# A change to a kernel

A Trainium2 kernel in raw Bass. Each change is traced through the code before it is run; then its result is given, and at the end why.

## The inputs

From the reference program:

~~~python
D_MODEL = 1024
BATCH = 1
SEQ = 256
DEPTH = 2
HEAD_DIM = 64
MIX_WIDTH = D_MODEL
N_HEADS_A = (MIX_WIDTH // 2) // (2 * HEAD_DIM)
DV_A = 2 * HEAD_DIM
N_HEADS_B = (MIX_WIDTH // 2) // HEAD_DIM
DILATED_PATTERNS = ((128, 1), (512, 4), (2048, 16))
N_HEADS_C = (MIX_WIDTH // 2) // HEAD_DIM
MOBA_BLOCK = 256
MOBA_TOPK = 3
MOBA_Q_CHUNK = 16
N_HEADS_D = (MIX_WIDTH // 2) // HEAD_DIM
FORGET_BIAS_INIT = 4.0
Q_BLOCK = 128
NUM_BUCKETS = 32
MAX_DISTANCE = 128
N_BIAS_HEADS = max(N_HEADS_A + N_HEADS_B, N_HEADS_C)
D_FF = -(-8 * D_MODEL // (3 * 256)) * 256
LN_EPS = 1e-5
DEEPNORM_ALPHA = (2 * DEPTH) ** 0.25
DEEPNORM_BETA = (8 * DEPTH) ** -0.25
ATTN_SCALE = HEAD_DIM ** -0.5
AB_SIZES = [N_HEADS_A * 2 * HEAD_DIM, N_HEADS_A * 2 * HEAD_DIM, N_HEADS_A * DV_A,
            N_HEADS_B * HEAD_DIM, N_HEADS_B * HEAD_DIM, N_HEADS_B * HEAD_DIM]
CD_SIZES = [N_HEADS_C * HEAD_DIM] * 3 + [N_HEADS_D * HEAD_DIM] * 3 + [N_HEADS_D]
IN_AB = sum(AB_SIZES)
TOP_K = 2
def setup_inputs(seed=0):
    out = dict(first_inputs(seed))
    for name, value in second_inputs(seed + 1).items():
        if name != "x":
            out[name + "_2"] = value
    return out
def setup_inputs(seed=0):
    import zlib
    import numpy as np
    out = dict(_drawn_inputs(seed))
    spreads = {}
    factors = {'diff_subln_g': 27.407,
     'conv_ln_b_2': 5.718,
     'lru_b_r_2': 8.0,
     'lru_b_i_2': 8.0,
     'b_group_2': 10.112,
     'b_expert_2': 13.875,
     'g_ple_2': 6.911,
     'conv_dw_b_2': 3.276}
    for name, (base, spread) in spreads.items():
        noise = np.random.default_rng([zlib.crc32(name.encode()), seed]).standard_normal(out[name].shape)
        drawn = base * np.exp(spread * noise) if base else spread * noise
        out[name] = jnp.asarray(drawn.astype(out[name].dtype))
    for name, factor in factors.items():
        out[name] = (out[name] * factor).astype(out[name].dtype)
    return out
~~~

## The kernel

This version passes the check below. Parts that the changes do not touch are left out, as marked.

~~~python
import math
from contextlib import ExitStack
import numpy as np
import concourse.bass as bass
from concourse import mybir
# ... lines 6 to 11 stand in the diff
T = 256
TT = T // P
D = 1024
KT = D // P
DEPTH = 2
DH = 64
D_FF = 2816
FT = D_FF // P
# ... lines 20 to 27 left out
CT = 4
# ... lines 29 to 32 left out
RING = 4
UNIT = 2048
ARING = 2
# ... lines 36 to 39 left out
VEC_AT = {}
_at = 0
for _name, _n in VECS:
    VEC_AT[_name] = _at
    _at += _n
N_VEC = _at
# ... lines 46 to 49 left out
UNIT_AT = {}
_at = 0
for _name, _n in STAGES:
    UNIT_AT[_name] = _at
    _at += _n
N_UNITS = _at
BANK_AT = {"v0": 0, "qk0": 4, "fi0": 12, "v1": 34, "qk1": 38, "fi1": 46, "z": 68}
NORMS = [("heads", 4), ("ln0", 8), ("ln1", 8), ("ln2", 8), ("ln3", 8), ("mix", 8), ("ple_proj", 8),
         ("conv", 4), ("ffn", 8), ("gate", 8), ("final", 8)]
SQ_AT = {}
# ... lines 60 to 65 left out
STAGED = 8
ADA_PIECES = 48
# ... lines 68 to 90 left out
            "head_rows": rows, "flip": np.ascontiguousarray(ident[::-1])}
# ... lines 92 to 98 stand in the diff
        wring = sb("wring", [P, RING, UNIT])
        aring = sb("aring", [P, ARING, UNIT])
        w13 = sb("w13", [P, 4, 4096])
        arena = sb("arena", [P, 8192])
# ... lines 103 to 108 left out
        vec = sb("vec", [P, N_VEC])
# ... lines 110 to 113 left out
        w_forget = sb("w_forget", [P, KT, 8])
        ada = sb("ada", [P, DEPTH, 48])
        ada_raw = sb("ada_raw", [P, 4])
        drv = sb("drv", [P, 4, 5, 8])
        mins = sb("mins", [P, MAPS, 2])
        den = sb("den", [P, MAPS, 2])
        small = sb("small", [P, 64])
# ... lines 121 to 124 left out
        qk = arena[:, 0:4096].rearrange("p (n t) -> p n t", t=T)
        val = arena[:, 4096:6144].rearrange("p (a n) -> p a n", a=TT)
        o = arena[:, 6144:8192].rearrange("p (n t) -> p n t", t=T)
        bias = arena2[:, 0:17 * 256].rearrange("p (n t) -> p n t", t=256)
# ... lines 129 to 131 left out
        gate_s = arena[:, FT * T:(FT + 2) * T].rearrange("p (n t) -> p n t", t=T)
# ... lines 133 to 144 left out
        cat = arena[:, 0:2048].rearrange("p (n t) -> p n t", t=T)
# ... lines 146 to 172 left out
        added_in, bias_rows = d_flat[0:16, 512:896], d_flat[0:16, 1536:1920]
# ... lines 174 to 180 stand in the diff
            return half(4 + n // 2, n % 2)
        consts_in = sem("consts_in")
        x_in = sem("x_in")
# ... lines 184 to 189 stand in the diff
        ada_done = sem("ada_done")
        silu_c = sem("silu_c")
        dve_seq, act_seq, pool_seq = sem("dve_seq"), sem("act_seq"), sem("pool_seq")
# ... lines 193 to 198 stand in the diff
        prob_ready, pt_mm, pt_copied, o_mm, o_copied = (sem(n) for n in (
            "prob_ready", "pt_mm", "pt_copied", "o_mm", "o_copied"))
        fd_mm, fd_in, fd_abs, fd_exp, fd_ready, fd_head = (sem(n) for n in (
            "fd_mm", "fd_in", "fd_abs", "fd_exp", "fd_ready", "fd_head"))
        head_std, o_ready = sem("head_std"), sem("o_ready")
        resid, centred, normed = sem("resid"), sem("centred"), sem("normed")
# ... lines 205 to 211 left out
        conv_done, dve_taps = sem("conv_done"), sem("dve_taps")
# ... lines 213 to 215 left out
        conv_norm, cat_ready = sem("conv_norm"), sem("cat_ready")
        xr_ready, gates_mm, gates_act, lru_l, lru_t, lru_u, gelu_a, gelu_b = (sem(n) for n in (
            "xr_ready", "gates_mm", "gates_act", "lru_l", "lru_t", "lru_u", "gelu_a", "gelu_b"))
# ... lines 219 to 237 left out
        def each_unit(eng, n, first, body, peel=0):
            for j in range(peel):
                body(j, None, j)
            whole = (n - peel) // RING
            if whole >= 2:
                with eng.Fori(0, whole) as i:
                    for k in range(RING):
                        body(peel + k, i, peel + k + i * RING)
                at = peel + whole * RING
            else:
                at = peel
            for j in range(at, n):
                body(j, None, j)
# ... lines 251 to 260 stand in the diff
                        ins = nce.scalar_tensor_tensor(conv[:, j, :], u_pad[:, j, t:t + T],
                                                       V("conv_w", j * CONV_W + t), conv[:, j, :], ALU.mult, ALU.add)
                    else:
                        ins = nce.tensor_scalar(conv[:, j, :], u_pad[:, j, 0:T], V("conv_w", j * CONV_W),
                                                V("conv_b", j), ALU.mult, ALU.add)
                    ins.then_inc(conv_done if t == CONV_W - 1 else taps, 1)
        block = ctx.enter_context(nc.Block())
        @block.sync
        def _(sp):
            def small_loads(loads, signal):
                for dst, src in loads:
                    sp.dma_start(dst, src).then_inc(signal, 16)
            small_loads(((table_in, a["table"]), (hot_in, a["hot"]), (added_in, a["added"]), (flip_in, a["flip"]),
# ... lines 274 to 280 stand in the diff
                    sp.dma_start(w13[:, 2 * which + s, :], a["w3" if which else "w1"][e2, s]).then_inc(
                        w13_loaded[which], 16)
            def load_w2(e2):
                for s in range(2):
                    sp.dma_start(arena[:, 4096 * s:4096 * (s + 1)], a["w2"][e2, s]).then_inc(w2_loaded, 16)
# ... lines 286 to 290 left out
            small_loads(((lam_in[:], a["lam_in"]), (bias[:, 16, :], a["causal"]), (w_forget[:], a["w_forget"]),
                         (w_route[:], a["w_route"]), (fsmall[0:8, 0:1], a["forget_b"]),
                         (fsmall[:, 1:9], a["head_rows"])), later_in)
# ... lines 294 to 311 stand in the diff
                load_w13(e2, 0)
                sp.wait_ge(up3, n)
                load_w13(e2, 1)
                sp.wait_ge(y1_mm, n)
# ... lines 316 to 328 left out
        def _(pool):
            seq = [0]
# ... lines 331 to 334 left out
            def ada_piece(k):
                if k >= STAGED + ARING:
                    pool.wait_ge(ada_done, k - ARING + 1)
                pool.dma_start(aring[:, k % ARING, :], a["ada"][k]).then_inc(a_loaded[k % ARING], 16)
            def pieces(lo, hi):
                for k in range(lo, hi):
# ... lines 341 to 349 stand in the diff
                    pool.wait_ge(normed, 8 * q + kt + 1)
                    nc.gpsimd.tensor_scalar(x[:, kt, :], d[:, kt, :], drv[:, q, 3, kt:kt + 1],
                                            drv[:, q, 4, kt:kt + 1], ALU.mult, ALU.add).then_inc(x_ready, 1)
# ... lines 353 to 361 stand in the diff
            link(nc.gpsimd.memset(cb[:], 0.0))
# ... lines 363 to 378 left out
        def _(pe):
            def unit(base, j, i):
                slot = (base + j) % RING
                pe.wait_ge(w_loaded[slot], (turn(j, i, base, RING) + 1) * 16)
                return slot
            def bank(stage, j, i):
                n = BANK_AT[stage] + j
# ... lines 386 to 440 stand in the diff
                base = SQ_AT[norm]
                for kt in range(n):
                    pe.wait_ge(sq_ready, base + kt + 1)
# ... lines 444 to 450 left out
            def attention(layer):
# ... lines 452 to 474 left out
                for i, (single, maps) in enumerate(items):
# ... lines 476 to 490 left out
                    if single:
                        hd = (maps[0] % 8) + 8 * (maps[0] // 8)
                        lo, width, at = hd * DH, DH, (hd % 2) * DH
                    else:
                        lo, width, at = i * P, P, 0
                    nc.tensor.matmul(psum[at:at + width, b, 0:T], val[:, 0, lo:lo + width], prob_t[:, i % 2, 0:T],
                                     start=True, stop=False)
                    nc.tensor.matmul(psum[at:at + width, b, P:T], val[:, 1, lo:lo + width], prob_t[:, i % 2, T:T + P],
                                     start=False, stop=True).then_inc(o_mm, 1)
# ... lines 500 to 513 stand in the diff
                    pe.wait_ge(bias_in, 16)
# ... lines 515 to 523 left out
                if layer == 0:
                    base = SQ_AT["heads"]
                    for i in range(4):
# ... lines 527 to 545 stand in the diff
                for kt in range(2):
                    last = nc.tensor.matmul(y_ps(n), wring[:, slot, kt * D + n * P:kt * D + (n + 1) * P],
                                            pt_in[:, kt, :], start=kt == 0, stop=kt == 1)
            last.then_inc(unit_done, 1)
# ... lines 550 to 570 left out
            for j in range(CT):
# ... lines 572 to 587 stand in the diff
            for b in range(4):
# ... lines 589 to 670 left out
            pe.wait_ge(sgt_c, n_all + 1)
# ... lines 672 to 678 stand in the diff
            act = act_e_
            seq = [0]
            f_act = ctx_act = None
            Id, Cp = ACT.Identity, ACT.Copy
            def A(out_ap, in_ap, func, **kw):
                return nc.scalar.activation(out_ap, in_ap, func, **kw)
# ... lines 685 to 697 left out
            act.dma_start(scratch, bias_rows).then_inc(bias_out, 16)
# ... lines 699 to 710 stand in the diff
                def exps(maps):
# ... lines 712 to 726 left out
            def layer_norm(q):
# ... lines 728 to 730 left out
                deviation(f"ln{q}", KT, D, eps_ln)
# ... lines 732 to 748 stand in the diff
                    act.wait_ge(later_in, LATER)
                    act.wait_ge(x_ready, 17)
                    A(f_x[0:8, :], psum[0:8, 3, 0:T], Id, bias=fsmall[0:8, 0:1]).then_inc(fd_in, 1)
# ... lines 752 to 760 left out
                if layer == 0:
                    for i in range(4):
                        act.wait_ge(o_copied, i + 1)
                        square("heads", i, o[:, i, :])
# ... lines 765 to 782 stand in the diff
            act.wait_ge(pad_zero, 2)
            for j in range(8):
                act.wait_ge(unit_done, UNIT_AT["z"] + j + 1)
                if j < 4:
                    if j >= 2:
                        act.wait_ge(bank_free, BANK_AT["z"] + j - 1)
                    A(gate_s[:, j % 2, :], half(j % 2, 1), ACT.Sigmoid).then_inc(gate_done, 1)
                else:
# ... lines 791 to 796 stand in the diff
# ... lines 797 to 800 left out
            for g in range(2):
                act.wait_ge(gates_mm, g + 1)
                for j in range(CT):
                    ins = A((g_r, g_i)[g][:, j, :], half(4 + 2 * g + j // 2, j % 2), ACT.Sigmoid,
                            bias=V("b_i" if g else "b_r", j))
# ... lines 806 to 817 left out
            deviation("conv", CT, 512, eps_rms)
# ... lines 819 to 824 stand in the diff
            deviation("ffn", KT, D, eps_rms)
# ... lines 826 to 865 left out
        def _(dve):
# ... lines 867 to 874 left out
            def ada_piece(k, slot, turn_, cols, bias_cols):
                if turn_ is None:
                    dve.wait_ge(staged_in[k], 16)
                else:
                    dve.wait_ge(a_loaded[slot], (turn_ + (1 - STAGED // ARING)) * 16)
                for t in range(2):
                    w = (staged(k) if turn_ is None else aring[:, slot, :])[:, t * D:(t + 1) * D]
                    v.tensor_tensor_reduce(out=w, in0=w, in1=cb[:], scale=1.0, scalar=0.0, op0=ALU.mult, op1=ALU.add,
                                           accum_out=ada_raw[:, 2 * slot + t:2 * slot + t + 1]).then_inc(ada_sum, 1)
                dve.wait_ge(ada_sum, k * 2 + 2)
                v.tensor_tensor(cols, ada_raw[:, 2 * slot:2 * slot + 2], bias_cols, ALU.add).then_inc(ada_done, 1)
            ada_cols = ada[:].rearrange("p l n -> p (l n)")
# ... lines 887 to 897 stand in the diff
                    link(stt(drv[:, q, 1, :], part(l, sc), 1.0, g, ALU.add, ALU.mult))
                    link(stt(drv[:, q, 2, :], part(l, sc), 1.0, b, ALU.add, ALU.mult))
                    link(v.tensor_tensor(drv[:, q, 2, :], drv[:, q, 2, :], part(l, sh), ALU.add))
                alpha = ALPHA if q < 3 else 1.0
                link(v.tensor_scalar(drv[:, q, 3, :], g, alpha, None, ALU.mult))
                v.tensor_scalar(drv[:, q, 4, :], b, alpha, None, ALU.mult).then_inc(drv_ready, 1)
                dve.wait_ge(drv_ready, q + 2)
# ... lines 905 to 919 left out
# ... lines 920 to 936 stand in the diff
# ... lines 937 to 942 left out
                def shift(maps):
# ... lines 944 to 976 left out
                def take_o(i, single, maps):
                    dve.wait_ge(o_mm, 12 * layer + i + 1)
                    tile, at, width = (maps[0] // 2, (maps[0] % 2) * DH, DH) if single else (i, 0, P)
# ... lines 980 to 994 left out
# ... lines 995 to 1005 stand in the diff
                    stt(d[:, kt, :], y_ps(kt), drv[:, q, 0, kt:kt + 1], x[:, kt, :], ALU.mult, ALU.add).then_inc(resid, 1)
                dve.wait_ge(mean_mm, q + 1)
                for kt in range(KT):
                    stt(d[:, kt, :], half(2, 0), -1.0 / D, d[:, kt, :], ALU.mult, ALU.add).then_inc(centred, 1)
# ... lines 1010 to 1021 stand in the diff
# ... lines 1022 to 1037 left out
                if layer == 0:
                    dve.wait_ge(std_ready, 1)
# ... lines 1040 to 1063 stand in the diff
            link(stt(small[:, 20:24], small[:, 40:44], 2.0, small[:, 20:24], ALU.mult, ALU.add))
            link(v.tensor_scalar(small[:, 20:24], small[:, 20:24], 8.0, None, ALU.mult))
            dve.wait_ge(pad_zero, 2)
# ... lines 1067 to 1074 stand in the diff
                    w = V("lru_w", j * LRU_W + t)
# ... lines 1076 to 1100 left out
            v.tensor_tensor(cat[:, CT:2 * CT, :], t_c, lru_g, ALU.mult).then_inc(lru_u, 5)
            dve.wait_ge(mean_mm, 5)
            for j in range(CT):
                stt(conv[:, j, :], half(2, 0), -1.0 / 512, conv[:, j, :], ALU.mult, ALU.add).then_inc(conv_norm, 1)
# ... lines 1105 to 1110 stand in the diff
            rms("ffn", x, "g_ffn", h, h_ready)
            dve.wait_ge(rc_in, 32)
            dve.wait_ge(route_mm, 1)
            tiles = lambda ap, n: ap.unsqueeze(1).to_broadcast([P, TT, n])
# ... lines 1115 to 1223 left out
    for layer, w in enumerate((ab, cd)):
# ... lines 1225 to 1239 left out
    ada = f["w_ada"].reshape(DEPTH, D, 24, 2, P).transpose(0, 2, 4, 3, 1).reshape(ADA_PIECES, P, UNIT)
# ... lines 1241 to 1266 left out
~~~

## The check

Each version is built for the chip and then run in the instruction-level simulator with its race detector on. The run must end, and the outputs must be finite and agree with the reference within bounds. A version can fail by a data race, a semaphore race, a deadlock, NaN or inf, wrong values, a read of memory that it has not written, or a refusal by the build. The simulator fills memory that was never written with NaN and refuses most reads of bytes that still belong to an earlier tile.

## Change 1, to the kernel above

~~~diff
--- before.py
+++ after.py
@@ -6,6 +6,7 @@
 from concourse.alu_op_type import AluOpType as ALU
 ACT = mybir.ActivationFunctionType
 F32 = mybir.dt.float32
+F32R = mybir.dt.float32r
 I32 = mybir.dt.int32
 AX_X = mybir.AxisListType.X
 P = 128
@@ -92,7 +93,9 @@
 def build(nc, a, out):
     ctx = ExitStack()
     with ctx:
+        where = {}
         def sb(name, shape, dt=F32):
+            where[name] = (nc.sbuf_base + 31) // 32 * 32
             return ctx.enter_context(nc.sbuf_tensor(name, shape, dt))
         def sem(name):
             return ctx.enter_context(nc.semaphore(name))
@@ -174,7 +177,13 @@
         psum = ctx.enter_context(nc.psum_tensor("psum", [P, 8, 512], F32))
         def staged(k):
             return w13[:, k // 2, (k % 2) * UNIT:(k % 2 + 1) * UNIT]
-        reversed_rows = w13[:, 0, :]
+        reversed_rows = w13[:].rearrange("p a n -> p (a n)")[:, 10240:14336]
+        def view(name, tensor, at, shape, dt=F32R):
+            return nc.alloc_sbuf_tensor_at(name, shape, dt, offset=where[tensor] + at)
+        w_hi, w_lo = view("w_hi", "w13", 0, [P, 2, UNIT]), view("w_lo", "w13", 16384, [P, 2, UNIT])
+        h_hi, h_lo = view("h_hi", "h", 0, [P, KT, T]), view("h_lo", "w13", 32768, [P, KT, T])
+        h_lo32 = view("h_lo32", "w13", 32768, [P, KT, T], F32)
+        act_hi, act_lo = view("act_hi", "arena", 0, [P, FT, T]), view("act_lo", "w13", 40960, [P, FT, T])
         def half(bank, i):
             return psum[:, bank, i * T:(i + 1) * T]
         def y_ps(n):
@@ -184,6 +193,9 @@
         later_in = sem("later_in")
         staged_in = [sem(f"staged_in{i}") for i in range(STAGED)]
         w_loaded = [sem(f"w_loaded{i}") for i in range(RING)]
+        w_hi_ready, w_split = sem("w_hi_ready"), sem("w_split")
+        hi_ready, lo_ready = sem("hi_ready"), sem("lo_ready")
+        act_split = sem("act_split")
         unit_done = sem("unit_done")
         bank_free = sem("bank_free")
         a_loaded = [sem(f"a_loaded{i}") for i in range(ARING)]
@@ -193,6 +205,7 @@
         bias_mm, bias_row, bias_out, bias_in = sem("bias_mm"), sem("bias_row"), sem("bias_out"), sem("bias_in")
         flip_mm, flipped = sem("flip_mm"), sem("flipped")
         drv_ready = sem("drv_ready")
+        h_whole, act_high = sem("h_whole"), sem("act_high")
         h_ready = sem("h_ready")
         x_ready = sem("x_ready")
         score_mm, score_rd, exp_done = sem("score_mm"), sem("score_rd"), sem("exp_done")
@@ -251,10 +264,20 @@
         def turn(j, i, base, period):
             t = (base + j) // period
             return t if i is None else t + i * (RING // period)
-        H_VERSION = {"v0": 1, "fi0": 2, "v1": 3, "fi1": 4, "z": 5, "route": 6, "pg": 7}
-        ADA_H = 8
-        def convolve(eng, nce, tiles, taps):
+        PLE, PG = UNIT_AT["ple"], UNIT_AT["pg"]
+        def split_no(k):
+            return k if k < PLE else k - 1
+        def unit_of(n):
+            return n if n < PLE else n + 1
+        def split_waits(eng, k, i):
+            n = split_no(k)
+            if n >= 2:
+                done = unit_of(n - 2) + 1
+                eng.wait_ge(unit_done, done if i is None else i * RING + done)
+            return n
+        def convolve(eng, nce, tiles, taps, between):
             for t in range(CONV_W):
+                between(t)
                 for k, j in enumerate(tiles):
                     if t:
                         eng.wait_ge(taps, 2 * (t - 1) + k + 1)
@@ -274,7 +297,10 @@
                          (vec[:], a["vecs"]), (cst[:], a["consts"])), consts_in)
             def load_unit(k):
                 if k >= RING:
-                    sp.wait_ge(unit_done, k - RING + 1)
+                    if k - RING == PLE:
+                        sp.wait_ge(unit_done, PLE + 1)
+                    else:
+                        sp.wait_ge(w_split, split_no(k - RING) + 1)
                 sp.dma_start(wring[:, k % RING, :], a["units"][k]).then_inc(w_loaded[k % RING], 16)
             def load_w13(e2, which):
                 for s in range(2):
@@ -294,18 +320,15 @@
             def unit_groups(lo, hi):
                 with sp.Fori(lo, hi) as i:
                     for k in range(RING):
-                        sp.wait_ge(unit_done, i * RING + (k - RING + 1))
+                        sp.wait_ge(w_split, i * RING + (k - RING + 1))
                         sp.dma_start(wring[:, k, :], a["units"][i * RING + k]).then_inc(w_loaded[k], 16)
-            early = UNIT_AT["fi0"] // RING + 1
-            unit_groups(1, early)
-            sp.wait_ge(ada_done, STAGED)
-            sp.wait_ge(flip_mm, 2)
+            groups = PLE // RING
+            unit_groups(1, groups)
+            for k in range(RING * groups, N_UNITS):
+                load_unit(k)
+            sp.wait_ge(unit_done, UNIT_AT["wout"] + 4)
             load_w13(0, 0)
             load_w13(0, 1)
-            unit_groups(early, N_UNITS // RING)
-            for k in range(RING * (N_UNITS // RING), N_UNITS):
-                load_unit(k)
-            sp.wait_ge(unit_done, UNIT_AT["wout"] + 4)
             load_w2(0)
             def load_pair(e2, n):
                 sp.wait_ge(up1, n)
@@ -341,9 +364,10 @@
                     ada_piece(k)
             pool.wait_ge(staged_in[STAGED - 1], 16)
             pieces(8, 10)
-            pool.wait_ge(h_ready, 8)
+            pool.wait_ge(hi_ready, 8)
+            pool.wait_ge(lo_ready, 8)
             nc.gpsimd.tensor_scalar(x[:], x[:], ALPHA, None, ALU.mult).then_inc(x_ready, 1)
-            pieces(10, 26)
+            pieces(10, 22)
             def layer_norm_x(q):
                 pool.wait_ge(drv_ready, q + 2)
                 for kt in range(KT):
@@ -353,9 +377,10 @@
             layer_norm_x(0)
             with pool.Fori(0, 11) as i:
                 for s in range(ARING):
-                    pool.wait_ge(ada_done, i * 2 + (26 + s - ARING + 1))
-                    pool.dma_start(aring[:, s, :], a["ada"][i * 2 + (26 + s)]).then_inc(a_loaded[s], 16)
+                    pool.wait_ge(ada_done, i * 2 + (22 + s - ARING + 1))
+                    pool.dma_start(aring[:, s, :], a["ada"][i * 2 + (22 + s)]).then_inc(a_loaded[s], 16)
             layer_norm_x(1)
+            pieces(44, 48)
             layer_norm_x(2)
             layer_norm_x(3)
             pool.wait_ge(ada_done, ADA_PIECES)
@@ -386,55 +411,88 @@
                 if n >= 2:
                     pe.wait_ge(bank_free, n - 1 if i is None else i * RING + (n - 1))
                 return n % 2
-            def to_features(stage, n_units, h_needed, src=h, src_ready=None):
+            def split_unit(base, j, i):
+                n = split_no(base + j) + 1
+                pe.wait_ge(w_split, n if i is None else i * RING + n)
+                return split_no(base + j) % 2
+            def high(version, kt, first):
+                if first:
+                    pe.wait_ge(hi_ready, 8 * version + kt + 1)
+            def low(version, kt, first):
+                if first:
+                    pe.wait_ge(lo_ready, 8 * version + kt + 1)
+            def to_features(stage, n_units, version):
                 base = UNIT_AT[stage]
                 def body(j, i, idx):
-                    slot, b = unit(base, j, i), bank(stage, j, i)
+                    slot, b = split_unit(base, j, i), bank(stage, j, i)
+                    w = lambda part, kt, s: part[:, slot, kt * 256 + s * P:kt * 256 + (s + 1) * P]
                     for s in range(2):
                         for kt in range(KT):
-                            if j == 0 and s == 0 and h_needed:
-                                pe.wait_ge(h_ready, h_needed + kt + 1)
-                            last = nc.tensor.matmul(half(b, s), wring[:, slot, kt * 256 + s * P:kt * 256 + (s + 1) * P],
-                                                    src[:, kt, :], start=kt == 0, stop=kt == KT - 1)
+                            high(version, kt, j == 0 and s == 0)
+                            nc.tensor.matmul(half(b, s), w(w_hi, kt, s), h_hi[:, kt, :], start=kt == 0 and s == 0,
+                                             stop=False, skip_group_check=True)
+                            nc.tensor.matmul(half(b, s), w(w_lo, kt, s), h_hi[:, kt, :], start=False, stop=False,
+                                             skip_group_check=True)
+                    for s in range(2):
+                        for kt in range(KT):
+                            low(version, kt, j == 0 and s == 0)
+                            last = nc.tensor.matmul(half(b, s), w(w_hi, kt, s), h_lo[:, kt, :], start=False,
+                                                    stop=kt == KT - 1, skip_group_check=True)
                     last.then_inc(unit_done, 1)
                 each_unit(pe, n_units, base, body)
-            def to_tokens(stage, n_units, h_needed):
+            def to_tokens(stage, n_units, version):
                 base = UNIT_AT[stage]
                 def body(j, i, idx):
-                    slot, b = unit(base, j, i), bank(stage, j, i)
+                    slot, b = split_unit(base, j, i), bank(stage, j, i)
+                    w = lambda part, kt: part[:, slot, kt * 256:(kt + 1) * 256]
+                    tok = lambda part, kt, t: part[:, kt, t * P:(t + 1) * P]
                     for t in range(TT):
                         for kt in range(KT):
-                            if j == 0 and t == 0:
-                                pe.wait_ge(h_ready, h_needed + kt + 1)
-                            last = nc.tensor.matmul(half(b, t), h[:, kt, t * P:(t + 1) * P],
-                                                    wring[:, slot, kt * 256:(kt + 1) * 256],
-                                                    start=kt == 0, stop=kt == KT - 1)
+                            high(version, kt, j == 0 and t == 0)
+                            nc.tensor.matmul(half(b, t), tok(h_hi, kt, t), w(w_hi, kt), start=kt == 0 and t == 0,
+                                             stop=False, skip_group_check=True)
+                            nc.tensor.matmul(half(b, t), tok(h_hi, kt, t), w(w_lo, kt), start=False, stop=False,
+                                             skip_group_check=True)
+                    for t in range(TT):
+                        for kt in range(KT):
+                            low(version, kt, j == 0 and t == 0)
+                            last = nc.tensor.matmul(half(b, t), tok(h_lo, kt, t), w(w_hi, kt), start=False,
+                                                    stop=kt == KT - 1, skip_group_check=True)
                     last.then_inc(unit_done, 1)
                 each_unit(pe, n_units, base, body)
-            def to_y(stage, src, wait):
+            def to_y(stage, version):
                 base = UNIT_AT[stage]
                 for j in range(4):
-                    slot = unit(base, j, None)
+                    slot = split_unit(base, j, None)
+                    w = lambda part, kt, s: part[:, slot, kt * 256 + s * P:kt * 256 + (s + 1) * P]
                     for s in range(2):
                         for kt in range(KT):
-                            if j == 0 and s == 0:
-                                wait(kt)
-                            last = nc.tensor.matmul(y_ps(2 * j + s), wring[:, slot, kt * 256 + s * P:kt * 256 + (s + 1) * P],
-                                                    src[:, kt, :], start=kt == 0, stop=kt == KT - 1)
+                            high(version, kt, j == 0 and s == 0)
+                            nc.tensor.matmul(y_ps(2 * j + s), w(w_hi, kt, s), h_hi[:, kt, :],
+                                             start=kt == 0 and s == 0, stop=False, skip_group_check=True)
+                            nc.tensor.matmul(y_ps(2 * j + s), w(w_lo, kt, s), h_hi[:, kt, :], start=False,
+                                             stop=False, skip_group_check=True)
+                    for s in range(2):
+                        for kt in range(KT):
+                            low(version, kt, j == 0 and s == 0)
+                            last = nc.tensor.matmul(y_ps(2 * j + s), w(w_hi, kt, s), h_lo[:, kt, :], start=False,
+                                                    stop=kt == KT - 1, skip_group_check=True)
                     last.then_inc(unit_done, 1)
-            def ffn_out(stage, n_fi):
+            def ffn_out(stage, layer):
                 base = UNIT_AT[stage]
                 def body(j, i, idx):
-                    slot = unit(base, j, i)
-                    pe.wait_ge(bank_free, n_fi + 2 * idx + 2)
+                    slot = split_unit(base, j, i)
+                    pe.wait_ge(act_split, FT * layer + 2 * idx + 2)
                     for s in range(2):
+                        tile = lambda part: part[:, bass.ds(idx * 2 + s, 1), :] if i is not None else part[:, 2 * j + s, :]
                         for n in range(KT):
-                            rhs = act[:, bass.ds(idx * 2 + s, 1), :] if i is not None else act[:, 2 * j + s, :]
-                            last = nc.tensor.matmul(y_ps(n), wring[:, slot, s * D + n * P:s * D + (n + 1) * P],
-                                                    rhs,
-                                                    start=j == 0 and s == 0 and n % 2 == 0,
-                                                    stop=i is None and j == FT // 2 - 1 and s == 1,
-                                                    skip_group_check=True)
+                            w = lambda part: part[:, slot, s * D + n * P:s * D + (n + 1) * P]
+                            for part_w, part_a in ((w_hi, act_hi), (w_lo, act_hi), (w_hi, act_lo)):
+                                last = nc.tensor.matmul(
+                                    y_ps(n), w(part_w), tile(part_a),
+                                    start=j == 0 and s == 0 and n % 2 == 0 and part_w is w_hi and part_a is act_hi,
+                                    stop=i is None and j == FT // 2 - 1 and s == 1 and part_a is act_lo,
+                                    skip_group_check=True)
                     last.then_inc(unit_done, 1)
                 each_unit(pe, FT // 2, base, body, peel=1)
             def sum_squares(norm, out_ap, n):
@@ -500,14 +558,15 @@
             pe.wait_ge(consts_in, CONSTS)
             nc.tensor.matmul(psum[0:16, 2, 0:384], table_in, hot_in, start=True, stop=True).then_inc(bias_mm, 1)
             for layer in range(DEPTH):
-                hv = 16 * layer
-                to_tokens(f"v{layer}", 4, hv)
-                to_features(f"qk{layer}", 8, 0)
+                version = 3 * layer
+                to_tokens(f"v{layer}", 4, version)
+                to_features(f"qk{layer}", 8, version)
                 if layer == 1:
                     pe.wait_ge(later_in, LATER)
-                    for kt in range(KT):
-                        last = nc.tensor.matmul(psum[0:8, 3, 0:T], w_forget[:, kt, :], h[:, kt, :],
-                                                start=kt == 0, stop=kt == KT - 1)
+                    for part in (h, h_lo32):
+                        for kt in range(KT):
+                            last = nc.tensor.matmul(psum[0:8, 3, 0:T], w_forget[:, kt, :], part[:, kt, :],
+                                                    start=kt == 0 and part is h, stop=kt == KT - 1 and part is h_lo32)
                     last.then_inc(fd_mm, 1)
                     pe.wait_ge(fd_in, 1)
                 else:
@@ -527,19 +586,13 @@
                         pe.wait_ge(sq_ready, base + i + 1)
                         nc.tensor.matmul(half(2 + i // 2, i % 2), ones, sq[:, i % 2, :], start=True,
                                          stop=True).then_inc(sq_used, 1)
-                n_o = 12 if layer == 0 else 28
-                def wait_o(kt, layer=layer, n_o=n_o):
-                    if layer == 0 and kt == 0:
-                        pe.wait_ge(o_ready, 4)
-                    if kt == 0:
-                        pe.wait_ge(o_copied, n_o)
-                to_y(f"wo{layer}", o, wait_o)
+                to_y(f"wo{layer}", version + 1)
                 layer_norm(2 * layer)
-                to_features(f"fi{layer}", 22, hv + 8)
-                ffn_out(f"fo{layer}", BANK_AT[f"fi{layer}"])
+                to_features(f"fi{layer}", 22, version + 2)
+                ffn_out(f"fo{layer}", layer)
                 layer_norm(2 * layer + 1)
             sum_squares("mix", half(3, 0), KT)
-            to_features("z", 8, 32)
+            to_features("z", 8, 6)
             slot = unit(UNIT_AT["ple"], 0, None)
             pe.wait_ge(ple_in, 16)
             for n in range(KT):
@@ -572,16 +625,12 @@
                 last = nc.tensor.matmul(half(2, 0), ones, conv[:, j, :], start=j == 0, stop=j == CT - 1)
             last.then_inc(mean_mm, 1)
             sum_squares("conv", half(3, 0), CT)
-            def wait_cat(kt):
-                if kt == 0:
-                    pe.wait_ge(cat_ready, 4)
-                    pe.wait_ge(lru_u, 8)
-            to_y("wout", cat, wait_cat)
+            to_y("wout", 7)
             sum_squares("ffn", half(3, 0), KT)
             for t in range(TT):
                 for kt in range(KT):
                     if t == 0:
-                        pe.wait_ge(h_ready, 40 + kt + 1)
+                        pe.wait_ge(h_ready, kt + 1)
                     last = nc.tensor.matmul(psum[:, 0, t * 64:t * 64 + 36], h[:, kt, t * P:(t + 1) * P],
                                             w_route[:, kt, :], start=kt == 0, stop=kt == KT - 1)
             last.then_inc(route_mm, 1)
@@ -672,7 +721,15 @@
             scatter(False, True).then_inc(scattered, 1)
             sum_squares("gate", half(3, 0), KT)
             pe.wait_ge(x_ready, 49)
-            to_y("pg", h, lambda kt: pe.wait_ge(h_ready, 48 + kt + 1))
+            for j in range(4):
+                slot = unit(PG, j, None)
+                for s in range(2):
+                    for kt in range(KT):
+                        if j == 0 and s == 0:
+                            pe.wait_ge(h_ready, 8 + kt + 1)
+                        last = nc.tensor.matmul(y_ps(2 * j + s), wring[:, slot, kt * 256 + s * P:kt * 256 + (s + 1) * P],
+                                                h[:, kt, :], start=kt == 0, stop=kt == KT - 1)
+                last.then_inc(unit_done, 1)
             sum_squares("final", half(3, 0), KT)
         @block.scalar
         def _(act_e_):
@@ -699,12 +756,25 @@
             act.wait_ge(drv_ready, 1)
             act.wait_ge(x_in, 16)
             for kt in range(KT):
-                A(h[:, kt, :], x[:, kt, :], Id, scale=small[:, kt:kt + 1], bias=ada[:, 0, kt:kt + 1]).then_inc(h_ready, 1)
+                A(h_hi[:, kt, :], x[:, kt, :], Id, scale=small[:, kt:kt + 1], bias=ada[:, 0, kt:kt + 1]).then_inc(hi_ready, 1)
+            for k in range(2):
+                act.wait_ge(w_loaded[k], 16)
+                A(w_hi[:, k, :], wring[:, k, :], Cp).then_inc(w_hi_ready, 1)
             act.wait_ge(bias_out, 16)
             toeplitz = bass.AP(scratch.tensor, 0, [[1, P], [384, 16], [1, 256]])
             act.dma_start(reversed_rows.rearrange("p (n t) -> p n t", t=256), toeplitz).then_inc(bias_in, 16)
             act.wait_ge(lam_sum, 2)
             A(small[:, 12:14], small[:, 10:12], ACT.Exp).then_inc(lam_exp, 1)
+            def split(k, i=None):
+                if k == PLE or k >= PG:
+                    return
+                n = split_waits(act, k, i)
+                act.wait_ge(w_loaded[k % RING], ((k // RING + 1) if i is None else i + (k // RING + 1)) * 16)
+                A(w_hi[:, n % 2, :], wring[:, k % RING, :], Cp).then_inc(w_hi_ready, 1)
+            def high_parts(src, wait):
+                for kt in range(KT):
+                    wait(kt)
+                    A(h_hi[:, kt, :], src[:, kt, :], Cp).then_inc(hi_ready, 1)
             def attention(layer):
                 items = [(0, [2 * i, 2 * i + 1]) for i in range(4)] if layer == 0 else [(1, [i]) for i in range(8)]
                 items += [(1, [8 + i]) for i in range(8)]
@@ -732,17 +802,19 @@
                 if q < 3:
                     for kt in range(KT):
                         act.wait_ge(normed, 8 * q + kt + 1)
-                        A(h[:, kt, :], d[:, kt, :], Id, scale=drv[:, q, 1, kt:kt + 1],
-                          bias=drv[:, q, 2, kt:kt + 1]).then_inc(h_ready, 1)
+                        A(h_hi[:, kt, :], d[:, kt, :], Id, scale=drv[:, q, 1, kt:kt + 1],
+                          bias=drv[:, q, 2, kt:kt + 1]).then_inc(hi_ready, 1)
             for layer in range(DEPTH):
                 for j in range(4):
                     act.wait_ge(unit_done, UNIT_AT[f"v{layer}"] + j + 1)
                     A(val[:, :, j * 256:(j + 1) * 256], psum[:, j % 2, :].rearrange("p (a n) -> p a n", a=TT),
                       Cp).then_inc(bank_free, 1)
+                    split(UNIT_AT[f"v{layer}"] + j + 2)
                 def take_qk(j, i, idx, layer=layer):
                     act.wait_ge(unit_done, UNIT_AT[f"qk{layer}"] + idx + 1)
                     dst = (arena[:, bass.ds(idx * 512, 512)] if i is not None else arena[:, j * 512:(j + 1) * 512])
                     A(dst, psum[:, j % 2, :], Cp, scale=-DH ** -0.5 if j % 4 < 2 else 1.0).then_inc(bank_free, 1)
+                    split(UNIT_AT[f"qk{layer}"] + j + 2, i)
                 each_unit(act, 8, 0, take_qk)
                 if layer == 1:
                     act.wait_ge(fd_mm, 1)
@@ -765,18 +837,30 @@
                     act.wait_ge(sq_used, 4)
                     A(d_flat[:, 0:1024], psum[:, 2:4, :].rearrange("p b n -> p (b n)"), ACT.Sqrt, scale=1.0 / P,
                       bias=eps_ln).then_inc(std_ready, 1)
+                def wait_o(kt, layer=layer):
+                    if kt == 0:
+                        act.wait_ge(o_copied, 28 if layer else 12)
+                    if layer == 0 and kt < 4:
+                        act.wait_ge(o_ready, kt + 1)
+                high_parts(o, wait_o)
+                for j in range(4):
+                    split(UNIT_AT[f"wo{layer}"] + j + 2)
                 layer_norm(2 * layer)
                 def gate(j, i, idx, layer=layer):
                     n = BANK_AT[f"fi{layer}"] + j
                     act.wait_ge(unit_done, UNIT_AT[f"fi{layer}"] + idx + 1)
-                    act.wait_ge(bank_free, BANK_AT[f"fi{layer}"] + idx - 1)
+                    if i is not None or j >= 2:
+                        act.wait_ge(act_split, FT * layer + idx - 1)
                     A(gate_s[:, j % 2, :], half(j % 2, 0), ACT.Silu).then_inc(gate_done, 1)
-                each_unit(act, 22, 0, gate)
+                    split(UNIT_AT[f"fi{layer}"] + j + 2, i)
+                each_unit(act, 22, 0, gate, peel=2)
+                each_unit(act, FT // 2, 0, lambda j, i, idx, layer=layer: split(UNIT_AT[f"fo{layer}"] + j + 2, i), peel=1)
                 layer_norm(2 * layer + 1)
             for kt in range(KT):
                 act.wait_ge(x_ready, 25 + kt + 1)
                 square("mix", kt, x[:, kt, :])
             deviation("mix", KT, D, eps_rms)
+            high_parts(h_lo32, lambda kt: act.wait_ge(h_whole, kt + 1))
             A(small[:, 28:32], V("lam", 0, 4), ACT.Abs).then_inc(lru_abs, 1)
             act.wait_ge(lru_abs, 1)
             A(small[:, 28:32], small[:, 28:32], ACT.Exp, scale=-1.0).then_inc(lru_abs, 1)
@@ -791,6 +875,8 @@
                     act.wait_ge(bank_free, BANK_AT["z"] + 4)
                     A(l_pad[:, j - 4, PL:PL + T], half(j % 2, 0), Cp)
                     A(lru_g[:, j - 4, :], half(j % 2, 1), ACT.Gelu_apprx_tanh).then_inc(bank_free, 1)
+                split(UNIT_AT["z"] + j + 2)
+            split(UNIT_AT["wout"] + 1)
             act.wait_ge(unit_done, UNIT_AT["ple"] + 1)
             act.wait_ge(ada_done, ADA_PIECES)
             A(aring[:, 0, :], psum[:, 4:8, :].rearrange("p b n -> p (b n)"), Cp).then_inc(e_copied, 1)
@@ -819,6 +905,14 @@
             for j in range(CT):
                 act.wait_ge(conv_norm, 4 + j + 1)
                 A(cat[:, j, :], conv[:, j, :], ACT.Silu, scale=V("conv_ln_g", j), bias=V("conv_ln_b", j)).then_inc(cat_ready, 1)
+            def wait_cat(kt):
+                if kt < CT:
+                    act.wait_ge(cat_ready, kt + 1)
+                else:
+                    act.wait_ge(lru_u, 8)
+            high_parts(cat, wait_cat)
+            split(UNIT_AT["wout"] + 2)
+            split(UNIT_AT["wout"] + 3)
             for kt in range(KT):
                 act.wait_ge(x_ready, 33 + kt + 1)
                 square("ffn", kt, x[:, kt, :])
@@ -887,11 +981,36 @@
             def pieces(lo, hi):
                 for k in range(lo, hi):
                     ada_piece(k, k % 2, None if k < STAGED else k // 2, ada_cols[:, 2 * k:2 * k + 2], V("b_ada", 2 * k, 2))
+            def split(k, i=None):
+                if k == PLE or k >= PG:
+                    return
+                n = split_waits(dve, k, i)
+                dve.wait_ge(w_hi_ready, n + 1 if i is None else i * RING + (n + 1))
+                v.tensor_tensor(w_lo[:, n % 2, :], wring[:, k % RING, :], w_hi[:, n % 2, :].bitcast(F32),
+                                ALU.subtract).then_inc(w_split, 1)
+            def low_parts(version, src):
+                for kt in range(KT):
+                    dve.wait_ge(hi_ready, 8 * version + kt + 1)
+                    v.tensor_tensor(h_lo[:, kt, :], src[:, kt, :], h[:, kt, :], ALU.subtract).then_inc(lo_ready, 1)
+            def scaled_low_parts(version, src, scale, shift):
+                for kt in range(KT):
+                    seq[0] += 1
+                    v.tensor_scalar(h_lo32[:, kt, :], src[:, kt, :], scale[:, kt:kt + 1], shift[:, kt:kt + 1], ALU.mult,
+                                    ALU.add).then_inc(dve_seq, 1)
+                for kt in range(KT):
+                    dve.wait_ge(dve_seq, seq[0] - KT + kt + 1)
+                    dve.wait_ge(hi_ready, 8 * version + kt + 1)
+                    v.tensor_tensor(h_lo[:, kt, :], h_lo32[:, kt, :], h[:, kt, :], ALU.subtract).then_inc(lo_ready, 1)
+            def piece_at(k, i, step=RING // 2):
+                if i is None:
+                    return pieces(k, k + 1)
+                ada_piece(i * step + k, k % 2, i * (step // 2) + k // 2, ada_cols[:, bass.ds(i * (2 * step) + 2 * k, 2)],
+                          vec[:, bass.ds(i * (2 * step) + (VEC_AT["b_ada"] + 2 * k), 2)])
             def derive(q):
                 layer = q // 2
                 part = lambda l, n: ada[:, l, 8 * n:8 * n + 8]
                 g, b = V("ln_g", 8 * q, 8), V("ln_b", 8 * q, 8)
-                dve.wait_ge(ada_done, ADA_PIECES if q else 24)
+                dve.wait_ge(ada_done, (20, 32, 48, 48)[q])
                 link(v.tensor_scalar(drv[:, q, 0, :], part(layer, 5 if q % 2 else 2), 1.0, None, ALU.add))
                 if q < 3:
                     l, sc, sh = ((0, 4, 3), (1, 1, 0), (1, 4, 3))[q]
@@ -920,17 +1039,24 @@
             pieces(0, 8)
             dve.wait_ge(ada_done, 8)
             v.tensor_scalar(small[:, 0:8], ada[:, 0, 8:16], 1.0, None, ALU.add).then_inc(drv_ready, 1)
+            dve.wait_ge(drv_ready, 1)
+            dve.wait_ge(x_in, 16)
+            scaled_low_parts(0, x, small[:, 0:8], ada[:, 0, 0:8])
+            split(0)
+            split(1)
             dve.wait_ge(later_in, LATER)
             for n in range(2):
                 l0, l1 = lam_in[:, 128 * n:128 * n + 64], lam_in[:, 128 * n + 64:128 * n + 128]
                 v.tensor_tensor_reduce(out=l0, in0=l0, in1=l1, scale=1.0, scalar=0.0, op0=ALU.mult, op1=ALU.add,
                                        accum_out=small[:, 10 + n:11 + n]).then_inc(lam_sum, 1)
-            pieces(8, 24)
+            for j in range(12):
+                split(UNIT_AT["v0"] + j + 2)
+                if j < 10:
+                    pieces(8 + j, 9 + j)
             dve.wait_ge(lam_exp, 1)
             link(v.tensor_tensor(small[:, 14:15], small[:, 13:14], small[:, 12:13], ALU.subtract))
             link(v.tensor_scalar(small[:, 14:15], small[:, 14:15], -LAMBDA_INIT, None, ALU.add))
             link(v.tensor_scalar(small[:, 15:16], V("subln_g"), 1.0 - LAMBDA_INIT, None, ALU.mult))
-            derive(0)
             def attention(layer):
                 items = [(0, [2 * i, 2 * i + 1]) for i in range(4)] if layer == 0 else [(1, [i]) for i in range(8)]
                 items += [(1, [8 + i]) for i in range(8)]
@@ -995,11 +1121,12 @@
             def invert(norm):
                 dve.wait_ge(std_ready, NORM_NO[norm] + 1)
                 link(v.reciprocal(rstd[:], rstd[:]))
+            H_BEFORE = (2, 3, 5, 6)
             def layer_norm(q):
                 if q % 2:
                     dve.wait_ge(unit_done, UNIT_AT[f"fo{q // 2}"] + 11)
                 dve.wait_ge(x_ready, 1 + 8 * q)
-                dve.wait_ge(h_ready, 8 * q + 8)
+                dve.wait_ge(hi_ready, 8 * H_BEFORE[q])
                 for kt in range(KT):
                     if q % 2 == 0:
                         dve.wait_ge(unit_done, UNIT_AT[f"wo{q // 2}"] + kt // 2 + 1)
@@ -1010,12 +1137,19 @@
                 invert(f"ln{q}")
                 for kt in range(KT):
                     v.tensor_tensor(d[:, kt, :], d[:, kt, :], rstd[:], ALU.mult).then_inc(normed, 1)
+                if q < 3:
+                    dve.wait_ge(normed, 8 * q + 8)
+                    scaled_low_parts(H_BEFORE[q], d, drv[:, q, 1, :], drv[:, q, 2, :])
             def rms(norm, src, gain, dst, signal):
                 invert(norm)
                 for kt in range(KT):
                     stt(dst[:, kt, :], src[:, kt, :], V(gain, kt), rstd[:], ALU.mult, ALU.mult).then_inc(signal, 1)
             for layer in range(DEPTH):
                 if layer == 1:
+                    for j in range(12):
+                        split(UNIT_AT["v1"] + j + 2)
+                        if j < 6:
+                            pieces(42 + j, 43 + j)
                     derive(2)
                     derive(3)
                     dve.wait_ge(fd_exp, 1)
@@ -1040,24 +1174,38 @@
                     link(v.reciprocal(d_flat[:, 0:1024], d_flat[:, 0:1024]))
                     for i in range(4):
                         stt(o[:, i, :], o[:, i, :], small[:, 15:16], d[:, i, :], ALU.mult, ALU.mult).then_inc(o_ready, 1)
+                low_parts(3 * layer + 1, o)
+                for j in range(4):
+                    split(UNIT_AT[f"wo{layer}"] + j + 2)
+                    if layer == 0 and j < 2:
+                        pieces(18 + j, 19 + j)
+                if layer == 0:
+                    derive(0)
                 layer_norm(2 * layer)
                 def gated(j, i, idx, layer=layer):
                     dve.wait_ge(gate_done, 22 * layer + idx + 1)
-                    dst = act[:, bass.ds(idx, 1), :] if i is not None else act[:, j, :]
-                    v.tensor_tensor(dst, gate_s[:, j % 2, :], half(j % 2, 1), ALU.mult).then_inc(bank_free, 1)
+                    tile = lambda part: part[:, bass.ds(idx, 1), :] if i is not None else part[:, j, :]
+                    n = FT * layer + idx
+                    v.tensor_tensor(gate_s[:, j % 2, :], gate_s[:, j % 2, :], half(j % 2, 1), ALU.mult).then_inc(bank_free, 1)
+                    dve.wait_ge(bank_free, BANK_AT[f"fi{layer}"] + idx + 1)
+                    v.tensor_copy(tile(act_hi), gate_s[:, j % 2, :]).then_inc(act_high, 1)
+                    dve.wait_ge(act_high, n + 1)
+                    v.tensor_tensor(tile(act_lo), gate_s[:, j % 2, :], tile(act), ALU.subtract).then_inc(act_split, 1)
+                    split(UNIT_AT[f"fi{layer}"] + j + 2, i)
+                    if layer == 0 and j % 2 == 0:
+                        piece_at(20 + j // 2, i)
+                each_unit(dve, FT, 0, gated, peel=2)
+                def behind_ffn_out(j, i, idx, layer=layer):
+                    split(UNIT_AT[f"fo{layer}"] + j + 2, i)
                     if layer == 0:
-                        if i is None:
-                            pieces(24 + j, 25 + j)
-                        else:
-                            k = idx + 24
-                            ada_piece(k, j % 2, (24 + j) // 2 + i * 2, ada_cols[:, bass.ds(k * 2, 2)],
-                                      vec[:, bass.ds(k * 2 + VEC_AT["b_ada"], 2)])
-                each_unit(dve, 22, 0, gated)
+                        piece_at(31 + j, i, RING)
+                each_unit(dve, FT // 2, 0, behind_ffn_out, peel=1)
                 if layer == 0:
-                    pieces(46, 48)
                     derive(1)
                 layer_norm(2 * layer + 1)
-            rms("mix", x, "g_mix", h, h_ready)
+            rms("mix", x, "g_mix", h_lo32, h_whole)
+            dve.wait_ge(h_whole, 8)
+            low_parts(6, h_lo32)
             dve.wait_ge(lru_abs, 2)
             log1p(small[:, 28:32], small[:, 32:36], small[:, 36:40], small[:, 40:44])
             link(v.tensor_scalar(small[:, 20:24], V("lam", 0, 4), -1.0, 0.0, ALU.mult, ALU.max))
@@ -1067,8 +1215,11 @@
             for j in range(CT):
                 dve.wait_ge(gate_done, 44 + j + 1)
                 v.tensor_tensor(u_pad[:, j, PU:PU + T], gate_s[:, j % 2, :], half(j % 2, 0), ALU.mult).then_inc(bank_free, 1)
+                split(UNIT_AT["z"] + j + 2)
             dve.wait_ge(bank_free, BANK_AT["z"] + 4)
-            convolve(dve, v, (0, 1), dve_taps)
+            convolve(dve, v, (0, 1), dve_taps, between=lambda t: split(UNIT_AT["z"] + 6 + t // 8) if t in (4, 12) else None)
+            split(UNIT_AT["wout"])
+            split(UNIT_AT["wout"] + 1)
             dve.wait_ge(bank_free, BANK_AT["z"] + 8)
             for j in range(CT):
                 for t in range(LRU_W):
@@ -1105,6 +1256,9 @@
             invert("conv")
             for j in range(CT):
                 v.tensor_tensor(conv[:, j, :], conv[:, j, :], rstd[:], ALU.mult).then_inc(conv_norm, 1)
+            low_parts(7, cat)
+            split(UNIT_AT["wout"] + 2)
+            split(UNIT_AT["wout"] + 3)
             for kt in range(KT):
                 dve.wait_ge(unit_done, UNIT_AT["wout"] + kt // 2 + 1)
                 v.tensor_tensor(x[:, kt, :], x[:, kt, :], y_ps(kt), ALU.add).then_inc(x_ready, 1)
~~~

### Trace

1. Hunks, in order.
   - `F32R` added; `where` records SBUF addresses. Views placed on `w13`: `w_hi` 0–16384, `w_lo` 16384–32768, `h_lo`/`h_lo32` 32768–40960, `act_lo` 40960–63488. `h_hi` lies over `h`, `act_hi` over `arena`; `reversed_rows` moves to bytes 40960–57344.
   - Seven semaphores added.
   - `split_no`, `unit_of`, `split_waits` added; `convolve` gains `between`.
   - SP: ring refills wait on `w_split`; `load_w13(0, …)` moves after wout.
   - Pool: ada pieces regrouped, x scaling waits on `hi_ready`/`lo_ready`.
   - PE: three products per stage; o, cat and ffn waits replaced; route and pg renumbered on `h_ready`.
   - ACT: high parts and unit splits. DVE: low parts, splits, `act_hi`/`act_lo`, pieces 8–47 spread out.

2. Bytes of `w13` (65536 per partition). `staged(k)` covers 8192k to 8192k+8192, so pieces 0–7 fill everything. Could a split write over an unread piece? ACT waits `drv_ready, 1`, which DVE raises after `ada_done, 8`; DVE's `h_lo32` follows the same wait. The Toeplitz DMA is issued on ACT after that too. `act_lo` covers `reversed_rows`, but is written only in `gated`, after the attention that used the flipped bias. `load_w13` now waits `unit_done, UNIT_AT["wout"] + 4`, after the last use of `w_hi`, `w_lo` and `h_lo`.

3. Unit numbers. Taking stages in the order PE runs them, a layer has 4+8+4+22+11 = 49 units: z 98–105, `PLE` 106, wout 107–110, `PG` 111.
   - SP: `groups` = 26, so the loop loads 4–103; first wait `w_split` 1, correct for unit 0.
   - Unit 110 follows PLE in its slot and waits `unit_done` 107. Unit 111 follows 107: `split_no` 106, wait 107. Correct.

4. Does every unit get split exactly once on both engines?
   - ACT: 0,1; v0 2–5; qk0 6–13; wo0 14–17; fi0 18–39; fo0 40–50; layer 1 51–99; z asks 100–107 with 106 skipped; then 108, 109, 110.
   - DVE: 0,1; twelve give 2–13; wo0 14–17; fi0 18–39; fo0 40–50; layer 1 likewise; z 100–103; `between` at t=4 and 12 gives 104, 105; then 107–110.
   - The order is the same, so `n + 1` on `w_hi_ready` and `w_split` names the right unit. In loops the step is 4, so the parity of `n % 2` and the ring slot hold.

5. Reuse of a weight half. For k=109, n=108, `unit_of(106)` = 107, wait `unit_done` 108: wout 0, the former user of slot 0. `unit_done` comes from the last matmul; the Trainium skill's TensorE page states that matmuls complete in program order. That unit itself needed `w_split`, so DVE's read of the old `w_hi` is finished as well.

6. Can the z stage deadlock? DVE at t=4 needs `w_hi_ready` 105, from ACT j=4, which needs unit 102 done and `bank_free` z+4 from DVE's own j=3, already issued. At t=12, split 105 needs unit 103 done; that needs `w_split` 104 and the bank DVE freed. ACT j=7 splits 107 after unit 105, which needs DVE's t=12 split. ACT splits 108 before waiting for ple. No cycle.

7. Ada pieces. The DVE loop takes 8–17, wo0 takes 18, 19; Pool loads through 21 before `layer_norm_x(0)`, so `derive(0)` (needs 20) is fed. `gated` with peel 2: j=0 gives 20; j=2 gives 21+2i, slot 1, turn 10+i; j=4 gives 22+2i, slot 0, turn 11+i; last trip 29, 30. ffn_out: 31, then 32–35 and 36–39 with step 4 and turn `i*2 + k//2`, then 40, 41. `derive(1)` needs columns through 63, pieces through 31: wait 32 suffices. Pool's final loop load, 43, waits `ada_done` 42, which 41 gives. Then 42–47 in layer 1, the last four loaded by Pool's `pieces(44, 48)`.

8. PSUM bits. `start` now only at kt 0, s 0 with the first product. By the skill's PSUM page this clears the whole bank, so the second half's first product overwrites. In `ffn_out`, the start on even n clears the bits of odd n, whose first product follows. No partial sum is cleared: halves of one bank start once. Products are hi·hi, lo·hi, hi·lo.

9. h versions: 0 start, 1 o, 2 ln0, 3 ln1, 4 o, 5 ln2, 6 mix, 7 cat; `H_BEFORE` = (2,3,5,6) matches. Is old `h_hi` still read when rewritten? Version 1 follows `o_copied` and ACT's own waits on every qk unit; version 2 follows `normed`, which follows all of wo; version 7 follows z j=7. The low parts wait `hi_ready`, inheriting these. In-place `low_parts(6, h_lo32)` waits `hi_ready` 48+kt+1, after ACT has read the source. Pool's scaling of x waits `lo_ready` 8, after both readers of x.

10. Removed waits. wo's `o_ready`/`o_copied` now sit in `wait_o` on ACT; per kt up to 4, then program order. `wait_cat` likewise; kt ≥ 4 waits `lru_u, 8`. PE may begin wout earlier, writing bank 4, but ACT had read the gates there before its first high part of version 7.

11. Gated tile. `gate_s` product, wait on `bank_free`, copy to `act_hi`, wait on `act_high`, subtract to `act_lo`, then `act_split`. ACT rewrites `gate_s` slot idx%2 after `act_split` idx−1, i.e. tile idx−2 complete. PE waits 2·idx+2. `gate_s` starts at column 5632, where `act_hi` ends.

12. Operands. Every F32R matmul operand is written through an F32R view; the forget product uses F32 on all sides. Subtractions read `h` or `act`, the same bytes as F32. DVE and ACT write SBUF there; legal.

13. `convolve` now requires `between`. The printed call passes it, for tiles 0 and 1. How tiles 2 and 3 are made is not in printed lines; another unchanged caller would be refused by Python at build. Remaining `h_ready` waits in omitted lines are also unseen. Neither is evidence of a fault.

14. Weighing: no certain or possible fault follows from printed lines. The riskiest new access is the rewriting of the two weight halves; `split_waits` with `eng.wait_ge(unit_done, …)` closes it. The residual risk is the unseen caller of step 13. Forecast: it passes.

Verdict before the run: it passes the check (chance of passing: 69 in 100).

### Result

The version read memory that it had not written, or went out of bounds.

~~~text
RuntimeError: Attempt to read data for sbuf tensor h (id: 12) accessed memory that's potentially conflicting with
  - h_hi_51 (line 182, 
~~~

## Trying a fix

The message names a read through tensor `h` and a conflicting tensor `h_hi_51`; its line 182 is the `return nc.alloc_sbuf_tensor_at` line inside `view`, in the failing version. The change makes ACT write the high parts through `h_hi`, a separate tensor on h's bytes. Version 0's `scaled_low_parts` then subtracts `h[:, kt, :]`, although those bytes now belong to `h_hi`; step 12 took equal bytes for enough. `low_parts` does the same. So does `tile(act)` after the write of `tile(act_hi)`, and the forget product reads `h` and `h_lo32` after `h_hi` and `h_lo` were written. Each read must go through the tensor that wrote, cast to F32, as the weight split already does with `w_hi`. Keeping the separate F32R tensors leaves the matmul operands' writers unchanged.

~~~diff
--- before.py
+++ after.py
@@ -564,8 +564,8 @@
                 if layer == 1:
                     pe.wait_ge(later_in, LATER)
-                    for part in (h, h_lo32):
+                    for part in (h_hi, h_lo):
                         for kt in range(KT):
-                            last = nc.tensor.matmul(psum[0:8, 3, 0:T], w_forget[:, kt, :], part[:, kt, :],
-                                                    start=kt == 0 and part is h, stop=kt == KT - 1 and part is h_lo32)
+                            last = nc.tensor.matmul(psum[0:8, 3, 0:T], w_forget[:, kt, :], part[:, kt, :].bitcast(F32),
+                                                    start=kt == 0 and part is h_hi, stop=kt == KT - 1 and part is h_lo)
                     last.then_inc(fd_mm, 1)
                     pe.wait_ge(fd_in, 1)
@@ -992,5 +992,6 @@
                 for kt in range(KT):
                     dve.wait_ge(hi_ready, 8 * version + kt + 1)
-                    v.tensor_tensor(h_lo[:, kt, :], src[:, kt, :], h[:, kt, :], ALU.subtract).then_inc(lo_ready, 1)
+                    v.tensor_tensor(h_lo[:, kt, :], src[:, kt, :], h_hi[:, kt, :].bitcast(F32),
+                                    ALU.subtract).then_inc(lo_ready, 1)
             def scaled_low_parts(version, src, scale, shift):
                 for kt in range(KT):
@@ -1001,5 +1002,6 @@
                     dve.wait_ge(dve_seq, seq[0] - KT + kt + 1)
                     dve.wait_ge(hi_ready, 8 * version + kt + 1)
-                    v.tensor_tensor(h_lo[:, kt, :], h_lo32[:, kt, :], h[:, kt, :], ALU.subtract).then_inc(lo_ready, 1)
+                    v.tensor_tensor(h_lo[:, kt, :], h_lo32[:, kt, :], h_hi[:, kt, :].bitcast(F32),
+                                    ALU.subtract).then_inc(lo_ready, 1)
             def piece_at(k, i, step=RING // 2):
                 if i is None:
@@ -1191,5 +1193,6 @@
                     v.tensor_copy(tile(act_hi), gate_s[:, j % 2, :]).then_inc(act_high, 1)
                     dve.wait_ge(act_high, n + 1)
-                    v.tensor_tensor(tile(act_lo), gate_s[:, j % 2, :], tile(act), ALU.subtract).then_inc(act_split, 1)
+                    v.tensor_tensor(tile(act_lo), gate_s[:, j % 2, :], tile(act_hi[:].bitcast(F32)),
+                                    ALU.subtract).then_inc(act_split, 1)
                     split(UNIT_AT[f"fi{layer}"] + j + 2, i)
                     if layer == 0 and j % 2 == 0:
~~~

All four printed reads across overlapping tensors now use the tensor that last wrote the bytes, with the same bits, shapes and semaphore counts. The remaining reads of `h` follow writes by `rms` through `h`, and `h_lo32` is read only after its own writes. The new risk is the cast of the whole `act_hi` before a loop-dependent index. A left-out read, or a race that the early stop hid, could still fail the run; passing is somewhat more likely. Chance of passing: 66 in 100.

The patched version passed the check.

The run confirms that the four hunks together get past the check; none was run alone, and the patched version was not run on a chip. It reads the same bytes in the same order as before, so the patch only quiets the check. No overlap and no part of the change is given up. "The remaining reads of `h` follow writes by `rms` through `h`" is printed for "ffn" but rests on left-out lines for the `PG` stage. The line that places `act` on the bytes of `act_hi` is also left out.

## Why change 1 failed

The deciding rule is the check's own statement that it refuses most reads of bytes that still belong to an earlier tile; the message applies it to separately named tensors that share an address. Before the change, the printed lines wrote and read `h` under one name. `hi_ready` ordered the value but did not change the holder. The bytes, address and semaphores stay the same, so from the code a chip would read the same ordered bytes; not run on a chip.

The trace in hindsight. Step 12 went wrong: "Subtractions read `h` or `act`, the same bytes as F32." It settled address, dtype and engine, and assumed that the same bytes may be read under any tensor's name. `alloc_sbuf_tensor_at` in `view` makes separate tensors, while `h` is its own `sb` tensor. Pairing `A(h_hi[:, kt, :], …)` with the later `h[:, kt, :]` operand shows the mismatch.

The same step passed the forget product as "F32 on all sides", though it reads `h` after `h_hi` was written and `h_lo32` after `h_lo` was written. Step 11 let `tile(act)` through in the same way: it listed the copy to `act_hi` and the subtraction without noting the name read. Whether these reads would have failed alone was not run.

Step 2 checked the overlays for time order only; its byte ranges hold. Step 9's "The low parts wait `hi_ready`, inheriting these" misses the first loop of `scaled_low_parts`, which writes the same bytes through `h_lo32` before that wait; in `layer_norm` DVE's own waits on `unit_done` put those writes after the old readers, so this was not the fault. Step 14 was therefore false in saying that no possible fault follows from the printed lines. Its choice of the weight halves as the riskiest access, and of the unseen `convolve` caller as the residual risk, missed the fault.

To carry over. When a change lays separately allocated tensors over existing ones, list for each read the allocated tensor through which those bytes were last written; right order and equal addresses do not satisfy this simulator for most reads that go through another allocated tensor. Slices and casts of one tensor still belong to that tensor.
